# A change to a kernel

A Trainium2 kernel in raw Bass. Each change is traced through the code before it is run; then its result is given, and at the end why.

## The inputs

From the reference program:

~~~python
D_MODEL = 1024
BATCH = 1
SEQ = 128
DEPTH = 2
DEC_BATCH = 1
DEC_SEQ = 128
PAST_LEN = 128
GRID_W = 64
N_MIXERS = 2
EPS = 1e-6
D_RNN = 1280
LRU_BLOCKS = 16
LRU_BLOCK = D_RNN // LRU_BLOCKS
CONV_W = 4
CONV_LEFT = 2
LRU_C = 8.0
N_HEADS = 8
HEAD_DIM = 64
V_DIM = 2 * HEAD_DIM
QK_W = N_HEADS * 2 * HEAD_DIM
ROPE_PAIRS = HEAD_DIM // 4
ROPE_THETA = 10000.0
Q_BLOCK = 128
N_EXPERTS = 64
N_GROUPS = 8
TOPK_GROUPS = 4
TOP_K = 8
D_EXPERT = 256
D_SHARED = 256
ROUTED_SCALE = 2.5
kernel_name = 'hybrid_rglru_diffattn_moe_diffusion_step'
_drawn_inputs = setup_inputs
def setup_inputs(seed: int = 0) -> dict:
    key = jax.random.key(seed)
    ks = jax.random.split(key, 32)
    n_lru = (DEPTH + N_MIXERS - 1) // N_MIXERS
    n_attn = DEPTH // N_MIXERS
    D = D_MODEL
    def nrm(k, shape, scale):
        return jax.random.normal(k, shape, jnp.float32) * scale
    u = jax.random.uniform(ks[15], (n_lru, 2, D_RNN), jnp.float32, 0.9, 0.999)
    return {
        'x_prompt': nrm(ks[0], (BATCH, SEQ, D), 1.0),
        'x_sample': nrm(ks[1], (DEC_BATCH, DEC_SEQ, D), 1.0),
        'c': nrm(ks[2], (DEC_BATCH, D), 1.0),
        'state_lru': nrm(ks[3], (DEC_BATCH, n_lru, 2, D_RNN), 0.5),
        'cache_k': nrm(ks[4], (DEC_BATCH, n_attn, PAST_LEN, N_HEADS, 2 * HEAD_DIM), 1.0),
        'cache_v': nrm(ks[5], (DEC_BATCH, n_attn, PAST_LEN, N_HEADS, V_DIM), 1.0),
        'c_ctx': nrm(ks[6], (D,), 1.0),
        'mod_w': nrm(ks[7], (DEPTH, D, 6 * D), 0.5 * D ** -0.5),
        'mod_b': nrm(ks[8], (DEPTH, 6 * D), 0.02),
        'norm_g': 1.0 + nrm(ks[9], (DEPTH, 4, D), 0.05),
        'lru_w_in': nrm(ks[10], (n_lru, D, 2 * D_RNN), D ** -0.5),
        'lru_conv_w': nrm(ks[11], (n_lru, CONV_W, D_RNN), CONV_W ** -0.5),
        'lru_conv_b': nrm(ks[12], (n_lru, D_RNN), 0.02),
        'lru_gate_w': nrm(ks[13], (n_lru, 2, 2, LRU_BLOCKS, LRU_BLOCK, LRU_BLOCK), LRU_BLOCK ** -0.5),
        'lru_gate_b': nrm(ks[14], (n_lru, 2, 2, D_RNN), 0.1),
        'lru_lambda': jnp.log(u) - jnp.log1p(-u),
        'lru_w_out': nrm(ks[16], (n_lru, D_RNN, D), D_RNN ** -0.5),
        'attn_w_qkv': nrm(ks[17], (n_attn, D, 3 * QK_W), D ** -0.5),
        'attn_lambda': nrm(ks[18], (n_attn, 4, HEAD_DIM), 0.1),
        'attn_subln': 1.0 + nrm(ks[19], (n_attn, V_DIM), 0.05),
        'attn_w_o': nrm(ks[20], (n_attn, N_HEADS * V_DIM, D), (N_HEADS * V_DIM) ** -0.5),
        'moe_router': nrm(ks[21], (DEPTH, D, N_EXPERTS), D ** -0.5),
        'moe_router_bias': nrm(ks[22], (DEPTH, N_EXPERTS), 0.01),
        'moe_w_gate': nrm(ks[23], (DEPTH, N_EXPERTS, D, D_EXPERT), D ** -0.5),
        'moe_w_up': nrm(ks[24], (DEPTH, N_EXPERTS, D, D_EXPERT), D ** -0.5),
        'moe_w_down': nrm(ks[25], (DEPTH, N_EXPERTS, D_EXPERT, D), D_EXPERT ** -0.5),
        'shared_w_gate': nrm(ks[26], (DEPTH, D, D_SHARED), D ** -0.5),
        'shared_w_up': nrm(ks[27], (DEPTH, D, D_SHARED), D ** -0.5),
        'shared_w_down': nrm(ks[28], (DEPTH, D_SHARED, D), D_SHARED ** -0.5),
    }
def setup_inputs(seed=0):
    import zlib
    import numpy as np
    out = dict(_drawn_inputs(seed))
    spreads = {}
    factors = {}
    for name, (base, spread) in spreads.items():
        noise = np.random.default_rng([zlib.crc32(name.encode()), seed]).standard_normal(out[name].shape)
        drawn = base * np.exp(spread * noise) if base else spread * noise
        out[name] = __import__('jax').numpy.asarray(drawn.astype(out[name].dtype))
    for name, factor in factors.items():
        out[name] = (out[name] * factor).astype(out[name].dtype)
    return out
~~~

## The kernel

This version passes the check below. Parts that the changes do not touch are left out, as marked.

~~~python
import itertools
import math
from collections import namedtuple
from contextlib import ExitStack
import numpy as np
import concourse.bass as bass
from concourse import mybir
F32 = mybir.dt.float32
I32 = mybir.dt.int32
U32 = mybir.dt.uint32
BF16 = mybir.dt.bfloat16
ALU = mybir.AluOpType
ACT = mybir.ActivationFunctionType
AX = mybir.AxisListType.X
P = 128
NS = 2
T = NS * P
D = 1024
KD = D // P
# ... lines 20 to 25 left out
E = 64
# ... lines 27 to 30 left out
XITEMS = T * 8 // SLOTS
# ... lines 32 to 44 left out
SHARED_GATE, SHARED_UP, SHARED_DOWN = 4, 8, (12, 14)
MIDDLE = PASSES - len(BODY)
HALVED, EXTRAS = 5, 5
END_PLACES = (1, 2, 3)
FIRST_HALVES = 4
def column_ranks():
    big = iter(range(STATIC, STATIC + ROUNDS))
    mid = itertools.chain(range(RING, STATIC), range(STATIC + ROUNDS, E))
    lanes = [[(0, 2), (1, 2)], [(2, 2), (3, 2)]]
    n_mid = ROUNDS * (BODY.count("B") + 2 * BODY.count("A")) - (STATIC - RING)
    small = iter(range(STATIC + ROUNDS + n_mid, E))
    for _ in range(ROUNDS):
        for kind in BODY:
            if kind == "A":
                lanes.append([(next(mid), 2), (next(mid), 2)])
            elif kind == "B":
                lanes.append([(next(mid), 2), (next(small), 1), (next(small), 1)])
            else:
                lanes.append([(next(big), 3), (next(small), 1)])
    return [(rank, block) for places in lanes for rank, blocks in places for block in range(blocks)]
EPS = 1e-6
ROUTED = 2.5
BIG = 3.0e38
LAM0 = 0.8 - 0.6 * math.exp(-0.3)
SCALE = HD ** -0.5
SLOT = 6144
MB = 512
MODS = 24
N_EXPERT = (36, 112)
N_QKV, N_WO = 100, 106
QKV_ORDER = (0, 2, 4, 1, 3, 5)
EARLY = 4
FRONT = 16
MOD_ORDER = [0, 2, 1, 3] + list(range(4, MODS))
MOD_GROUPS = [(0, 2), (1, 3), tuple(range(4, 12)), (12, 13, 14, 15), (16, 17, 18), (19, 20), (21,), (22, 23)]
MOD_BANKS = (0, 7, 4, 5, 6, 7, 6, 7)
MOD_MOST = max(len(ms) for ms in MOD_GROUPS)
PROLOGUE = [("mod0", 0), ("mod2", 1), ("winA", 2), ("mod1", 3), ("mod3", 0), ("winB", 1), ("mod4", 0), ("mod5", 2),
            ("mod6", 1), ("mod7", 0), ("gel0", 2), ("gel1", 1), ("mod8", 0), ("mod9", 3), ("mod10", 0), ("wout0", 2),
            ("mod11", 3), ("mod12", 0), ("wout1", 1), ("mod13", 3), ("mod14", 2), ("mod15", 3)]
P_SLOT = dict(PROLOGUE)
P_VALUE = {name: 48 * [q for _, q in PROLOGUE[:i + 1]].count(place) for i, (name, place) in enumerate(PROLOGUE)}
GATE_BANKS = (0, 1, 2, 3, 7)
XM_BANKS = (6, 7, 2, 3)
FIRST_BANKS = (5, 5, 7, 7)
FIRST_SUMS = (0, 6)
Y_BANKS = (0, 2, 1, 3)
C_ID, C_TRI, C_ONE, C_IOTA, C_E, C_EPS, C_COS, C_SIN = 0, 128, 256, 384, 448, 449, 450, 514
C_SEL = 578
C_FOLD = C_SEL + NS * MOD_MOST
C_RANK = C_FOLD + E
C_PLACE = C_RANK + COLS
C_KEY = C_PLACE + COLS
C_STEP = C_KEY + 1
C_N = C_STEP + 4
def constants():
    c = np.zeros((P, C_N), np.float32)
    c[:, C_ID:C_ID + P] = np.eye(P)
    c[:, C_TRI:C_TRI + P] = np.triu(np.ones((P, P)))
    c[:, C_ONE:C_ONE + P] = 1.0
    c[:, C_IOTA:C_IOTA + 64] = np.arange(64)
    c[:, C_E] = np.arange(P)
    c[:, C_EPS] = EPS
    c[:, C_FOLD:C_FOLD + E] = np.tile(np.eye(E), (2, 1))
    for i in range(NS * MOD_MOST):
        c[i::32, C_SEL + i] = 1.0
    for i, (rank, block) in enumerate(column_ranks()):
        c[:, C_RANK + i], c[:, C_PLACE + i] = rank, -1.0 - 32 * block
    c[:, C_KEY] = E - 1 - np.arange(P)
    c[0:STATIC, C_KEY] = 1e5 * (STATIC - np.arange(STATIC))
    c[:, C_STEP:C_STEP + 4] = SLOTS * np.arange(4)
    pairs = HD // 4
    freqs = (10000.0 ** (-np.arange(pairs, dtype=np.float32) / pairs)).astype(np.float32)
    t = np.arange(P)
    ar = (t // 64).astype(np.float32)[:, None] * freqs
    ac = (t % 64).astype(np.float32)[:, None] * freqs
    c[:, C_COS:C_COS + HD] = np.concatenate([np.cos(ar), np.cos(ar), np.cos(ac), np.cos(ac)], 1)
    c[:, C_SIN:C_SIN + HD] = np.concatenate([-np.sin(ar), np.sin(ar), -np.sin(ac), np.sin(ac)], 1)
    return c
SEMAPHORES = """
shared_gate_loaded shared_up_loaded shared_down_loaded consts_loaded rows0_loaded rows_loaded x_loaded part0_loaded part1_loaded part2_loaded cache_loaded
slot0_loaded slot1_loaded slot2_loaded slot3_loaded
down0_loaded down1_loaded down2_loaded down3_loaded slot4_loaded slot5_loaded down4_loaded
gate0_loaded gate1_loaded gate_zeroed side_ready
vecs_turned vecs_ready cond_ready mod_summed mod_act mod_dve mod_done early_ready dve_step act_step
rms_in xn_ready xT_turned hT_dve hT_act end_gate_loaded gains_ready rows_turned rows_copied gains_stored gains_loaded
# ... lines 131 to 137 stand in the diff
sc_done nm_ready p_ready w_ready wt_turned wt_ready pv_done o_copied o_squared o_rms o_normed oT_turned
oT_act oT_dve caches_stored outputs_stored
""".split()
PAIR_SEMAPHORES = """
s_ready gathered xg_act xg_dve gu_done silu_ready h_ready h_turned hT_ready down_done
o_act o_dve wT_turned wT_ready scattered
""".split()
PLAN_DVE = {"keys_ready": 1, "cols_ready": 2, "nb_ready": 3, "m_cols_ready": 4}
PLAN_PE = {"keys_spread": 1, "ids_done": 2, "gate_done": 3, "hi_done": 4, "table_done": 5}
PLAN_PE.update({f"gate_done_{p}": 5 + p for p in range(1, HALVED + 1)})
PLAN_PE["extra_done"] = 6 + HALVED
PLAN_STEPS = len(PLAN_PE)
SEMAPHORES += PAIR_SEMAPHORES[:-1] + [f"x{L}_{n}" for L in (0, 1) for n in ["loaded"] + PAIR_SEMAPHORES]
class Steps:
    def __init__(self, eng, sem):
        self.eng, self.sem, self.n = eng, sem, 0
    def keep(self, ins):
        ins.then_inc(self.sem, 1)
        self.n += 1
    def settle(self):
        self.eng.wait_ge(self.sem, self.n)
def slot_value(n):
    start = 48 * [q for _, q in PROLOGUE].count(n % RING)
    expert = [e for n0 in N_EXPERT for e in range(n0, n0 + RING * GATE_LOADS)]
    halved = [n0 + RING * (GATE_LOADS - 1) + q for n0 in N_EXPERT for q in END_PLACES] + \
        list(range(N_EXPERT[1], N_EXPERT[1] + FIRST_HALVES))
    whole = tuple(range(N_QKV, N_QKV + 6)) + tuple(range(N_WO, N_WO + 4))
    return start + sum(16 if m in halved else 32 if m in expert else 48 if m in whole else 0 for m in range(n % RING, n + 1, RING))
def trunk(nc, a, outs, gains):
    y_prompt, y_sample, new_state, new_k, new_v = outs
    ctx = ExitStack()
    with ctx:
        def sb(name, shape, dt=F32):
            return ctx.enter_context(nc.sbuf_tensor(name, shape, dt))
        sem = {name: ctx.enter_context(nc.semaphore(name)) for name in SEMAPHORES}
        s = namedtuple("Signals", SEMAPHORES)(**sem)
        extra = [namedtuple("Extra", ["loaded"] + PAIR_SEMAPHORES)(
            *[sem[f"x{L}_{n}"] for n in ["loaded"] + PAIR_SEMAPHORES]) for L in (0, 1)]
        ring = sb("ring", [P, RING, SLOT])
        con = sb("con", [P, C_N])
        x = sb("x", [P, NS, D])
        hT = sb("hT", [P, KD, T])
        ggb = sb("ggb", [P, NS, D])
        diag = sb("diag", [P, 16, P])
        junk = sb("junk", [P, D])
        rows = sb("rows", [P, 4, P])
        vecs = sb("vecs", [P, 4, P])
        condT = sb("condT", [P, KD, 30 + NS * MOD_MOST])
# ... lines 186 to 189 left out
        sq = sb("sq", [P, 2, T])
# ... lines 191 to 194 left out
        PS = ctx.enter_context(nc.psum_tensor("PS", [P, 8, 512], F32))
        ident, tri, ones = con[:, C_ID:C_ID + P], con[:, C_TRI:C_TRI + P], con[:, C_ONE:C_ONE + P]
        iota, ecol, epsc = con[:, C_IOTA:C_IOTA + 64], con[:, C_E:C_E + 1], con[:, C_EPS:C_EPS + 1]
# ... lines 198 to 207 left out
                    v = v.rearrange("p (a b) -> p a b", a=shape[0])
                if len(shape) == 3:
                    v = v.rearrange("p (a b c) -> p a b c", a=shape[0], b=shape[1])
                return v
        c = Carve()
        xc = c(KR, T)
        gel = xc
        xpad_flat = c(KR * NS * 132)
        xpad = xpad_flat.rearrange("p (c s t) -> p c s t", c=KR, s=NS)
        Q = xpad_flat[:, 0:KR * T].rearrange("p (c t) -> p c t", c=KR)
        mrow_early = W[:, c.at:c.at + EARLY * MB].rearrange("p (b n) -> p b n", b=EARLY)
        RA0, IU0 = c(KR, T), c(KR, T)
        gates_fwd, gates_bwd = W[:, c.at:c.at + 2 * KR * T], ring[:, 3, 0:2 * KR * T]
        RA1, IU1 = c(KR, T), c(KR, T)
        RAs, IUs = [RA0, RA1], [IU0, IU1]
        G_STORES = [v.rearrange("p (g c w n) -> p g c w n", g=4, c=5, w=2) for v in (gates_fwd, gates_bwd)]
        ggb_flat = ggb[:, :, :].rearrange("p s n -> p (s n)")
        Qs = [[Q[:, k, :] for k in range(KR)],
              [ggb_flat[:, k * T:(k + 1) * T] for k in range(KD)]
              + [junk[:, k * T:(k + 1) * T] for k in range(KR - KD)]]
        sides = [ring[:, 2 - half, 5120:5120 + 3 * T].rearrange("p (c t) -> p c t", c=3) for half in range(2)]
        mrow_late, mrow_last = (ring[:, q, 4096:6144].rearrange("p (b n) -> p b n", b=4) for q in (0, 3))
        both16 = sb("both16", [P, P])
        sp = both16[:, 0:12 * KR].rearrange("p (i n) -> p i n", i=6)
        hl = sb("hl", [P, 2, KR])
        hlT = rows[0:2 * KR, 1, :]
        c = Carve()
        parts = [junk[:, :].bitcast(BF16), c(D).bitcast(BF16), c(D).bitcast(BF16)]
        xg, hE, hT2 = c(KD, P), c(F), c(2, P)
        wT32 = c(NS * P)
        c(D // 2 - NS * P)
        S = [c(P).bitcast(BF16).rearrange("p (s n) -> p s n", s=NS) for _ in range(2)]
        wT = [c(P).bitcast(BF16) for _ in range(2)]
        wslot = c(8)
        posL, com3 = c(ITEMS, NS), c(3 * ITEMS * NS // 2).bitcast(BF16).rearrange("p (s e q) -> p s e q", s=NS, q=3)
        com_rest = c(NS, COLS)
        x_down_w = W[:, c.at:c.at + F * D // P]
        shg, shh = c(2, T), c(2, T)
        scores, sel, masked, rep, mask, comb, pp = (c(NS, E) for _ in range(7))
        gtop = c(NS, NG, 8)
        gsc, gm8, idxf, gmask = c(NS, NG), c(NS, 8), c(NS, 8), c(NS, NG)
        eq = c(NS, NG, TOPG)
        wsum = c(NS, 2)
        nb = c(1, 16)
        M, Mx, bM = c(COLS), c(XITEMS), c(XITEMS)
        key, above = c(E), c(E)
# ... lines 254 to 260 stand in the diff
        sh_in_w = ggb[:, :, :].rearrange("p s n -> p (s n)").rearrange("p (k f) -> p k f", k=KD)
        x_gate_w, x_up_w = (v.rearrange("p a n -> p (a n)") for v in (ggb[:, :, :], hT[:, :, :]))
        sh_down_w = hT[:, :, :].rearrange("p k t -> p (k t)").rearrange("p (c n) -> p c n", c=2)
        orest = diag_flat[:, 0:D]
        oparts = [diag_flat[:, D:D + D // 2].bitcast(BF16), diag_flat[:, D + D // 2:2 * D].bitcast(BF16),
                  rows[:, :, :].rearrange("p i n -> p (i n)").bitcast(BF16)]
        ident16, minus16 = both16[:, 0:P // 2].bitcast(BF16), both16[:, P // 2:P].bitcast(BF16)
        idx = sb("idx", [P, NS, 8], U32)
        xtab = xtab_place.bitcast(I32)
        X_IDS, X_COUNT = COLS, COLS + XITEMS
        c = Carve()
        qkv = c(3, NS, D)
        kv_c = c(2, D)
        qT, kT = c(H, NS, P), c(H, 3, P)
        ot = qkv[:, 0]
        oT = hT
        rope = junk[:, 512:1024]
        pr_flat = W[:, c.at:c.at + 2 * D]
        pr = c(2, 4, T)
        sst = sq[:, :, :].rearrange("p a t -> p (a t)")[:, 0:160].rearrange("p (a h c) -> p a h c", a=5, h=16)
        def as_rows(v):
            return v.rearrange("(k p) -> k p", p=P)
        ROW_SOURCES = [
            (0, 64, KD, as_rows(a["c_ctx"])), (0, 72, KD, as_rows(a["c"][0])),
            (0, 0, 64, a["norm_g"].rearrange("i j (k p) -> (i j k) p", p=P)),
            (1, 0, 96, a["mod_b"].rearrange("i (m p) -> (i m) p", p=P)),
            (2, 0, 4 * KR, a["lru_conv_w"][0].rearrange("j (k p) -> (j k) p", p=P)),
            (2, 40, KR, as_rows(a["lru_conv_b"][0])),
            (2, 50, 4 * KR, a["lru_gate_b"][0].rearrange("d g (k p) -> (d g k) p", p=P)),
            (2, 90, 2 * KR, a["lru_lambda"][0].rearrange("d (k p) -> (d k) p", p=P)),
            (3, 0, 2 * KR, a["state_lru"][0, 0].rearrange("d (k p) -> (d k) p", p=P)),
            (3, 20, 1, a["attn_subln"])]
        ROW_FIRST = 3
        ROW_REST = len(ROW_SOURCES) - ROW_FIRST
        ROW_LOADS = ROW_REST + 2
        lam_flat = lamrow[:, :, :].rearrange("p a d -> p (a d)")
        GAIN_ROWS = [(0, 32, rows[0:32, 0, :]), (32, 16, lam_flat[0:16, 0:P]), (48, 16, lam_flat[0:16, P:2 * P])]
        GAIN_BANKS = (4, 6, 1)
        router_w = sq[:, :, :].rearrange("p a t -> p (a t)").rearrange("p (k e) -> p k e", k=KD)
        ROW_TILES = [(80, 0), (96, 80), (110, 176), (21, 286)]
        GATE_DMAS = 20
        def conv_w(t, c):
            return vecs[:, 2, t * KR + c:t * KR + c + 1]
        def conv_b(c):
            return vecs[:, 2, 40 + c:41 + c]
        def gate_bias(dg, c):
            return vecs[:, 2, 50 + dg * KR + c:51 + dg * KR + c]
# ... lines 308 to 349 left out
        def mod_copied(eng, g):
            if g < DVE_GROUPS:
                eng.wait_ge(s.mod_dve, g + 2)
            else:
                eng.wait_ge(s.mod_act, g - DVE_GROUPS + 1)
# ... lines 355 to 419 left out
        def _(eng):
# ... lines 421 to 481 left out
            def extra_loads(L):
                xs = extra[L]
                eng.wait_ge(s.sh_summed, 4 * L + 4)
# ... lines 485 to 493 left out
            def moe_loads(L, first):
                for e, free in first:
                    eng.wait_ge(*free)
                    if e == "router":
                        eng.dma_start(router_w, a["moe_router"][L].rearrange("(k p) n -> p k n", p=P))\
# ... lines 499 to 523 left out
                for p in range(REFILLS):
                    if p == SHARED_GATE + 1:
                        eng.wait_ge(s.sh_summed, 4 * L + 1)
                        load_shared_in(sh_in_w, a["shared_w_up"][L], s.shared_up_loaded)
                    if p == SHARED_UP + 1:
                        eng.wait_ge(s.sh_summed, 4 * L + 2)
# ... lines 530 to 707 left out
        def _(eng):
            def mm(out, lhsT, rhs, first, last):
                return eng.matmul(out, lhsT, rhs, start=first, stop=last, skip_group_check=True)
# ... lines 711 to 734 left out
            def sum_mod(m):
# ... lines 736 to 745 left out
                at = NS * (MOD_MOST - 1 - i)
# ... lines 747 to 751 left out
            def turn_mods(group):
                mod_copied(eng, group)
# ... lines 754 to 756 left out
                for i in range(4):
                    out = PS[:, bank, first:first + step * len(ms)].rearrange("p (m n) -> p m n", n=step)
                    ins = mm(out[:, :, 2 * i:2 * i + 2], MOD_ROWS[group][:, i * P:(i + 1) * P],
                             con[:, C_SEL:C_SEL + NS * len(ms)].rearrange("p (m s) -> p m s", s=NS), True, True)
                ins.then_inc(s.mod_done, 1)
            def win(part, c, k0=0, k1=4):
# ... lines 763 to 767 left out
                for k in range(k0, k1):
                    first, last = part == "A" and k == 0 and c % 2 == 0, part == "B" and k == 3
                    ins = mm(PS[:, c // 2, c % 2 * T:(c % 2 + 1) * T], w[:, k, c * P:(c + 1) * P],
                             hT[:, 4 * "AB".index(part) + k, :], first, last)
                if c == KR - 1 and k1 == 4 or part == "B" and c % 2:
                    ins.then_inc(s.win_done, 1)
            def gelu_in(c):
# ... lines 775 to 780 left out
                for k in range(KD):
                    ins = mm(PS[:, GATE_BANKS[c % 5], 0:T], w[:, k, c % 5 * P:(c % 5 + 1) * P], hT[:, k, :],
                             k == 0, k == KD - 1)
                ins.then_inc(s.win_done, 1)
            def gate(i):
# ... lines 786 to 796 left out
                mm(PS[:, GATE_BANKS[i % 5], 0:T], store[:, 2 * g + half, cc, 0, :], xc[:, c, :], True, False)
                mm(PS[:, GATE_BANKS[i % 5], 0:T], store[:, 2 * g + half, cc, 1, :], near, False, True)\
# ... lines 799 to 803 left out
            def sum_first(m, half):
# ... lines 805 to 810 left out
                at = NS * (MOD_MOST - 1 - i)
# ... lines 812 to 818 left out
            def turn_first(half):
# ... lines 820 to 822 left out
                for i in (2 * half, 2 * half + 1):
                    ins = mm(out[:, :, 2 * i:2 * i + 2], MOD_ROWS[0][:, i * P:(i + 1) * P],
                             con[:, C_SEL:C_SEL + 2 * NS].rearrange("p (m s) -> p m s", s=NS), True, True)
# ... lines 826 to 878 left out
            for i in range(3 * KR, 4 * KR):
                gate(i)
            sum_mod(8)
            for c in range(5):
                gelu_in(c)
            sum_mod(9)
            for c in (5, 7, 9):
                gelu_in(c)
                if c < 9:
                    gelu_in(c + 1)
                    sum_mod(c // 2 + 8)
            turn_mods(2)
            eng.wait_ge(s.gelu_ready, KR)
            sum_mod(12)
            def wout(st, first, end):
                for c in range(first, end):
                    loaded(eng, f"wout{c // 5}")
                    eng.wait_ge(s.yT_ready, c + 1)
                    w = ring_view(f"wout{c // 5}", 5, D)
                    for half in range(2):
                        ins = mm(PS[:, 2 * st + half, :], gel[:, c, st * P:(st + 1) * P],
                                 w[:, c % 5, half * 512:(half + 1) * 512], c == 0, c == KR - 1)
                    if st == 1 and c == 4:
                        ins.then_inc(s.wout_half, 1)
                    if c == KR - 1:
                        ins.then_inc(s.mixer_done, 1)
            wout(0, 0, 5)
            eng.wait_ge(s.state_ready, 1)
            eng.wait_ge(s.gains_ready, 2)
            eng.transpose(PS[0:2 * KR, 6, 0:P], hl[:, :, :].rearrange("p d c -> p (d c)"), ident)\
               .then_inc(s.rows_turned, 1)
            turn_gains(0)
            wout(0, 5, KR)
            sum_mod(13)
            wout(1, 0, 8)
            norm_turn(1, 0)
            norm_turn(1, 1)
            loaded(eng, "wout1")
            eng.wait_ge(s.yT_ready, KR)
            for half in range(2):
                for c in (8, 9):
                    ins = mm(PS[:, 2 + half, :], gel[:, c, P:2 * P],
                             ring_view("wout1", 5, D)[:, c - 5, half * 512:(half + 1) * 512], False, c == KR - 1)
                ins.then_inc(s.mixer_done, 1)
            eng.wait_ge(s.rows_copied, 2)
            sum_mod(14)
            sum_mod(15)
# ... lines 926 to 934 stand in the diff
            router(0, 0)
            norm_turn(1, 2)
            norm_turn(1, 3)
            turn_mods(3)
            norm_done(1)
            def gather(sg_, j, Sb, ready=None):
                eng.wait_ge(sg_.s_ready, j + 1 if ready is None else ready)
                for half in range(2):
                    for i in range(4):
                        k = half * 4 + i
                        for part in range(3):
                            for st in range(NS):
                                ins = mm(PS[:, 6 + half, i * P:(i + 1) * P],
                                         parts[part][:, st * D + k * P:st * D + (k + 1) * P], Sb[:, st, :],
                                         part + st == 0, part + st == 3)
                    ins.then_inc(sg_.gathered, 1)
            def gate_up(sg_, j, places, wait_loaded, within=None):
                eng.wait_ge(sg_.xg_act, j + 1)
                eng.wait_ge(sg_.xg_dve, j + 1)
                wait_loaded()
                for k in range(KD):
                    for lo, n, q in places:
                        w = gate_place(q).rearrange("p (m k f) -> p k m f", m=2, k=KD)
                        ins = mm(PS[lo:lo + n, 6, :].rearrange("p (m f) -> p m f", m=2),
                                 xg[:, k, lo:lo + n], w[:, k], k == 0, k == KD - 1)
                    if within and k == 2:
                        within()
                ins.then_inc(sg_.gu_done, 1)
            def half_gate_up(j, half, places, done, within=None):
                for k in range(KD):
                    for lo, n, q in places:
                        at = 2048 * half + F * k
                        ins = mm(PS[lo:lo + n, 6, F * half:F * (half + 1)], xg[:, k, lo:lo + n],
                                 gate_place(q)[:, at:at + F], k == 0, k == KD - 1)
                    if within and k == 3:
                        within()
                if done:
                    ins.then_inc(done, 1)
            def turn_hidden(sg_, j):
                eng.wait_ge(sg_.h_ready, j + 1)
                for fc in range(2):
                    ins = eng.transpose(PS[:, 7, fc * P:(fc + 1) * P], hE[:, fc * P:(fc + 1) * P], ident)
                ins.then_inc(sg_.h_turned, 1)
            def down(sg_, j, places, wait_loaded):
                eng.wait_ge(sg_.hT_ready, j + 1)
                wait_loaded()
                for half in range(2):
# ... lines 982 to 1009 left out
            def moe(L):
                def pass_gate_up(p):
                    j = L * PASSES + p
                    def wait_loaded():
                        for q, times in gate_turn(p):
                            first_ = slot_value(N_EXPERT[L] + q) if q < RING else 32 * ((GATE_LOADS - 1) * L + 1)
                            eng.wait_ge(sem[f"slot{q}_loaded"], times * 32 + first_)
                    if p > HALVED:
                        gate_up(s, j, lanes(p, GATE_SLOTS), wait_loaded)
                        return
                    eng.wait_ge(s.xg_act, j + 1)
                    eng.wait_ge(s.xg_dve, j + 1)
                    wait_loaded()
                    half_gate_up(j, 0, lanes(p, GATE_SLOTS), s.plan_pe)
                    half_gate_up(j, 1, lanes(p, GATE_SLOTS), s.gu_done)
                def pass_down(p):
                    def wait_loaded():
                        for q, times in down_turn(p):
                            first_ = 16 * ((DOWN_LOADS if q < RING else DOWN_LOADS - 1) * L + 1)
                            eng.wait_ge(sem[f"down{q}_loaded"], times * 16 + first_)
                    down(s, L * PASSES + p, lanes(p, DOWN_SLOTS), wait_loaded)
                n = 2 * L + 1
                if L:
                    sum_mod(21)
                    sum_mod(22)
                    turn_mods(6)
                    sum_mod(23)
                    for b in range(4):
                        norm_turn(n, b)
                    eng.wait_ge(s.hT_dve, 2 * n + 2)
                    eng.wait_ge(s.hT_act, 2 * n + 2)
                    router(1, 0)
                    norm_done(n)
                router(L, 1).then_inc(s.router_summed, 1)
                def turn_plain(b):
                    st, half = divmod(b, 2)
                    for i in range(4):
                        k = half * 4 + i
                        ins = eng.matmul(PS[:, XM_BANKS[b], i * P:(i + 1) * P], hT[:, k, st * P:(st + 1) * P], ident,
                                         start=i == 0, stop=i == 3, is_transpose=True, skip_group_check=True)
                    ins.then_inc(s.xm_turned, 1)
                def shared_in(w, bank, fc, first=0, end=KD):
                    for k in range(first, end):
                        ins = mm(PS[:, bank, fc * T:(fc + 1) * T], w[:, k, fc * P:(fc + 1) * P], hT[:, k, :],
                                 k == 0, k == KD - 1)
                    return ins
                def rest_in_bank(part, b):
                    eng.wait_ge(s.xm_act, 12 * L + 4 * part + b + 1)
# ... lines 1058 to 1068 stand in the diff
                    turn_plain(b)
                for b in range(4):
                    rest_in_bank(0, b)
                if L:
                    turn_mods(7)
                for b in range(4):
                    rest_in_bank(1, b)
                eng.wait_ge(s.mask_ready, L + 1)
                mm(PS[:, 4, 0:E], tri, mask[:, 0, :], True, True)
                mm(PS[:, 4, E:2 * E], ones, mask[:, 0, :], True, False)
                mm(PS[:, 4, E:2 * E], tri, mask[:, 1, :], False, True)
                mm(PS[0:E, 5, 0:1], mask[:, 0, :], ones[:, 0:1], True, False)
                mm(PS[0:E, 5, 0:1], mask[:, 1, :], ones[:, 0:1], False, True).then_inc(s.ranks_done, 1)
                eng.wait_ge(s.xm_act, 12 * (L + 1))
                gather(s, L * PASSES, S[0])
                eng.wait_ge(s.plan_dve, PLAN_DVE["keys_ready"] + 4 * L)
                mm(PS[0:E, 3, 64:128], ones[0:E, 0:E], key[0:E, :], True, True).then_inc(s.plan_pe, 1)
                eng.wait_ge(s.pos_ready, L + 1)
                turn_slots(s, 0, L * PASSES, 0)
                def list_experts():
                    eng.wait_ge(s.plan_dve, PLAN_DVE["cols_ready"] + 4 * L)
                    mm(PS[0:1, 3, 128:128 + COLS], ecol[0:E, :], M[0:E, :], True, True).then_inc(s.plan_pe, 1)
                eng.wait_ge(s.xg_act, L * PASSES + 1)
                eng.wait_ge(s.xg_dve, L * PASSES + 1)
                for q in range(2):
                    eng.wait_ge(sem[f"slot{q}_loaded"], slot_value(N_EXPERT[L] + q))
                if L:
                    eng.wait_ge(s.halves_loaded, 16 * FIRST_HALVES)
                half_gate_up(L * PASSES, 0, lanes(0, GATE_SLOTS), s.plan_pe, list_experts)
                half_gate_up(L * PASSES, 1, lanes(0, GATE_SLOTS), s.gu_done)
                def plan_spread():
                    for st in range(NS):
                        eng.transpose(PS[0:E, 4, st * P:(st + 1) * P], pp[:, st, :], ident)
                        ins = eng.transpose(PS[0:E, 4, 256 + st * P:256 + (st + 1) * P], comb[:, st, :], ident)
                    ins.then_inc(s.ppT_turned, 1)
                    eng.wait_ge(s.plan_dve, PLAN_DVE["nb_ready"] + 4 * L)
                    eng.wait_ge(s.xtable_ready, 2 * L + 1)
                    mm(PS[0:E, 3, 8:9], tri[0:E, 0:E], nb[0:E, 0, 4:5], True, True)
                    mm(PS[0:1, 3, 16:17], nb[0:E, 0, 4:5], ones[0:E, 0:1], True, True).then_inc(s.plan_pe, 1)
                def plan_table():
                    eng.wait_ge(s.ppT_ready, L + 1)
                    for st in range(NS):
                        at = st * 2 * COLS
                        mm(PS[:, 2, at:at + COLS], ppT[0:E, st * P:(st + 1) * P], M[0:E, :], True, True)
                        ins = mm(PS[:, 2, at + COLS:at + 2 * COLS], combT[0:E, st * P:(st + 1) * P],
                                 M[0:E, :], True, True)
                    ins.then_inc(s.plan_pe, 1)
                def plan_extras():
                    eng.wait_ge(s.plan_dve, PLAN_DVE["m_cols_ready"] + 4 * L)
# ... lines 1118 to 1124 left out
                def shared_down(st):
                    eng.wait_ge(s.shared_down_loaded, 16 * (L + 1))
                    eng.wait_ge(s.sh_h, L + 1)
# ... lines 1128 to 1131 left out
                    ins.then_inc(s.sh_summed, 1)
                def shared_into_hidden(loaded_):
                    eng.wait_ge(loaded_, 16 * (L + 1))
                    shared_in(sh_in_w, 4, 0)
                    shared_in(sh_in_w, 4, 1).then_inc(s.sh_summed, 1)
                def one_pass(p):
# ... lines 1138 to 1177 left out
                    if p == SHARED_GATE:
                        eng.wait_ge(s.sh_silu, L + 1)
                    if p == SHARED_UP:
                        eng.wait_ge(s.sh_h, L + 1)
# ... lines 1182 to 1235 left out
            def project(pos, st, first, end):
# ... lines 1237 to 1241 left out
                for k in range(first, end):
                    ins = mm(PS[:, (2 * pos + st) % 4 if pos < 3 else st, :], hT[:, k, st * P:(st + 1) * P], w[:, k, :],
# ... lines 1244 to 1263 left out
            def score(u):
# ... lines 1265 to 1276 left out
                for hh in range(2):
                    h = h0 + hh
                    for comp in range(2):
# ... lines 1280 to 1282 left out
                        ins = mm(PS[:, score_bank(u) + comp, hh * T:hh * T + P * (st + 1)],
# ... lines 1284 to 1354 left out
            mod_copied(eng, 4)
# ... lines 1356 to 1420 left out
        def _(eng):
            act = Steps(eng, s.act_step)
            eng.dma_start(con[:, :], a["constants"]).then_inc(s.consts_loaded, 16)
# ... lines 1424 to 1433 left out
            def input_of(n, b, first=0, end=4):
                st, half = divmod(b, 2)
                eng.wait_ge(s.xT_turned, 4 * n + ((0, 2, 1, 3)[b] if n == 0 else b) + 1)
                for i in range(first, end):
                    k = half * 4 + i
                    ins = eng.activation(hT[:, k, st * P:(st + 1) * P], PS[:, norm_bank(n, b), i * P:(i + 1) * P],
# ... lines 1440 to 1442 left out
            def load_sigmoid():
                act.settle()
                act.keep(eng.activation(stat[:, 0, 0:1], epsc, ACT.Sigmoid))
# ... lines 1446 to 1495 left out
            def copy_mods(group):
                eng.wait_ge(s.mod_summed, mod_at(MOD_GROUPS[group][-1]) + 1)
                eng.copy(MOD_ROWS[group], PS[:, MOD_BANKS[group], :]).then_inc(s.mod_act, 1)
            eng.wait_ge(s.vecs_ready, 2)
            eng.activation(condT[:, :, NS * (MOD_MOST - 1):NS * MOD_MOST].rearrange("p k s -> p s k"),
# ... lines 1501 to 1514 left out
            for c in range(KR // 2):
                eng.wait_ge(s.win_done, 2 + c)
                eng.copy(xpad[:, 2 * c:2 * c + 2, :, 2:130],
                         PS[:, c, :].rearrange("p (c s t) -> p c s t", c=2, s=NS)).then_inc(s.xr_ready, 1)
            def sigmoids(g, d):
                for c in range(KR):
                    i = (2 * d + g) * KR + c
                    eng.wait_ge(s.gate_summed, i + 1)
                    eng.activation((RAs, IUs)[g][d][:, c, :], PS[:, GATE_BANKS[i % 5], 0:T], ACT.Sigmoid,
# ... lines 1524 to 1536 left out
            def gelus(first, end):
                for c in range(first, end):
                    eng.wait_ge(s.win_done, 1 + KR // 2 + c + 1)
                    eng.wait_ge(s.ix_ready, KR + c + 1)
                    eng.activation(gel[:, c, :], PS[:, GATE_BANKS[c % 5], 0:T], ACT.Gelu_apprx_tanh).then_inc(s.gelu_ready, 1)
            sigmoids(0, 0)
            sigmoids(1, 0)
            eng.wait_ge(s.xc_ready, KR)
            decays(0)
            sigmoids(0, 1)
            sigmoids(1, 1)
            decays(1)
            roots(0)
            roots(1)
            gelus(0, 5)
            gelus(5, 9)
            copy_mods(2)
            gelus(9, KR)
            eng.wait_ge(s.u_ready, 2 * KR)
            rms_of_y()
            rms_of_x(1, 0)
            input_of(1, 1)
            rms_of_second_y()
            rms_of_x(1, 1)
            eng.wait_ge(s.rms_in, 4)
            load_sigmoid()
            copy_mods(3)
            input_of(1, 3)
            def silu(sg_, j):
                eng.wait_ge(sg_.gu_done, j + 1)
                eng.activation(sg, PS[:, 6, 0:F], ACT.Silu).then_inc(sg_.silu_ready, 1)
            def copy_hidden(sg_, j):
                eng.wait_ge(sg_.h_turned, j + 1)
                eng.copy(hT2.rearrange("p f n -> p (f n)"), PS[:, 7, 0:F]).then_inc(sg_.hT_ready, 1)
            def copy_gathered(sg_, j):
                eng.wait_ge(sg_.gathered, 2 * j + 1)
                eng.copy(xg[:, 0:4, :].rearrange("p k n -> p (k n)"), PS[:, 6, :]).then_inc(sg_.xg_act, 1)
            def copy_down(sg_, j):
                for half in range(2):
                    eng.wait_ge(sg_.down_done, 2 * j + half + 1)
                    eng.copy(oparts[0][:, half * 512:(half + 1) * 512], PS[:, 4 + half, :]).then_inc(sg_.o_act, 1)
                eng.wait_ge(sg_.o_dve, 3 * j + 2)
                eng.copy(oparts[1], orest).then_inc(sg_.o_act, 1)
            def copy_half_down(sg_, j):
                eng.wait_ge(sg_.down_done, 2 * j + 1)
                eng.copy(orest[:, 0:512], PS[:, 4, :]).then_inc(sg_.o_act, 3)
            def moe(L):
                n = 2 * L + 1
                if L:
                    norm_in(n)
                    copy_mods(7)
# ... lines 1588 to 1596 stand in the diff
                    eng.copy(part_rows(0, b), bank_rows(b)).then_inc(s.xm_act, 1)
                for part in (1, 2):
                    for b in range(4):
                        eng.wait_ge(s.xm_rest, 8 * L + 4 * (part - 1) + b + 1)
                        eng.copy(part_rows(part, b), bank_rows(b)).then_inc(s.xm_act, 1)
                act.settle()
                act.keep(eng.activation(stat[:, 0, 0:1], epsc, ACT.Silu))
                copy_gathered(s, L * PASSES)
                def shared_silu():
                    eng.wait_ge(s.sh_summed, 4 * L + 1)
                    eng.activation(shg.rearrange("p c t -> p (c t)"), PS[:, 4, :], ACT.Silu).then_inc(s.sh_silu, 1)
                def copy_plan():
                    eng.wait_ge(s.ppT_turned, L + 1)
                    act.keep(eng.copy(ppT[0:E, :], PS[0:E, 4, 0:T]))
                    eng.copy(combT[0:E, :], PS[0:E, 4, T:2 * T]).then_inc(s.ppT_ready, 1)
                def group(it, last, first=False, drained=False):
                    for i in range(2):
                        j = L * PASSES + it * 2 + i
                        silu(s, j)
                        copy_hidden(s, j)
                        if first and i == 0:
                            copy_plan()
                        if isinstance(it, int) and it * 2 + i == SHARED_GATE:
                            shared_silu()
                        if not ((last or drained) and i == 1):
                            copy_gathered(s, j + 1)
                        if last and i == 1:
                            copy_half_down(s, j)
                        else:
                            copy_down(s, j)
                group(0, False, True)
                for it in range(1, SHARED_GATE // 2 + 1):
                    group(it, False)
                with eng.Fori(SHARED_GATE // 2 + 1, MIDDLE // 2 - 1) as it:
                    group(it, False)
                group(MIDDLE // 2 - 1, False, drained=True)
                xs = extra[L]
                eng.wait_ge(s.xtable_ready, 2 * L + 2)
                count = eng.value_load(xtab[0:1, X_COUNT:X_COUNT + 1], min_val=0, max_val=XITEMS)
                def extra_item(i):
                    copy_gathered(xs, i)
                    eng.wait_ge(xs.gu_done, i + 1)
                    eng.activation(hE[0:64, :].rearrange("p (c q) -> p q c", c=2),
                                   PS[0:64, 6, 0:F].rearrange("p (q c) -> p q c", c=2), ACT.Silu)\
                       .then_inc(xs.silu_ready, 1)
                    eng.wait_ge(xs.down_done, i * 2 + 1)
                    eng.copy(orest[0:64, 0:512], PS[0:64, 4, :]).then_inc(xs.o_act, 3)
# ... lines 1644 to 1651 left out
            def copy_projected(pos):
                j = QKV_ORDER[pos]
                eng.wait_ge(s.qkv_summed, 2 * pos + 1)
                eng.copy(qkv[:, j // 2, 0, j % 2 * 512:(j % 2 + 1) * 512], PS[:, 2 * pos % 4 if pos < 3 else 0, :])\
                   .then_inc(s.qkv_act, 1)
            def copy_turned(g):
                eng.wait_ge(s.qk_turned, g + 1)
                eng.copy(TURNS[g][1], PS[:, 2 + g % 2, :].rearrange("p (h t) -> p h t", h=4)).then_inc(s.qkT_act, 1)
            def exps(u):
# ... lines 1661 to 1664 left out
                for i in range(4):
                    hh, comp = divmod(i, 2)
                    ins = eng.activation(pr[:, u % 2, i, 0:n],
                                         PS[:, score_bank(u) + comp, hh * T:hh * T + n], ACT.Exp,
# ... lines 1669 to 1673 left out
            def copy_weights(u):
# ... lines 1675 to 1678 left out
                eng.copy(wmT[:, u % 2, 0:n], PS[:, 6, 0:n]).then_inc(s.wt_ready, 1)
# ... lines 1680 to 1744 left out
        def _(eng):
# ... lines 1746 to 1752 left out
            def input_of(n, b, first=0, end=4):
                st, half = divmod(b, 2)
                eng.wait_ge(s.xT_turned, 4 * n + ((0, 2, 1, 3)[b] if n == 0 else b) + 1)
                for i in range(first, end):
                    k = half * 4 + i
                    ins = eng.tensor_scalar(hT[:, k, st * P:(st + 1) * P], PS[:, norm_bank(n, b), i * P:(i + 1) * P],
# ... lines 1759 to 1985 left out
            def hidden(sg_, j):
                eng.wait_ge(sg_.silu_ready, j + 1)
                eng.wait_ge(sg_.wT_ready, 5 * j + 5)
                eng.scalar_tensor_tensor(out=hE.rearrange("p (c q) -> p c q", c=2),
                                         in0=sg.rearrange("p (q c) -> p c q", c=2), scalar=wslot[:, 0:1],
# ... lines 1991 to 2015 left out
            def route(L):
                eng.wait_ge(s.scores_ready, L + 1)
                dve.keep(eng.tensor_tensor(sel, scores, bc(bias[:, L, :], 1, NS), ALU.add))
# ... lines 2019 to 2055 left out
                dve.keep(eng.tensor_tensor(comb, scores, mask, ALU.mult))
# ... lines 2057 to 2063 left out
            def moe(L):
# ... lines 2065 to 2078 left out
                def shared_hidden():
                    eng.wait_ge(s.sh_silu, L + 1)
                    eng.wait_ge(s.sh_summed, 4 * L + 2)
                    eng.tensor_tensor(shh.rearrange("p c t -> p (c t)"), shg.rearrange("p c t -> p (c t)"), PS[:, 4, :],
                                      ALU.mult).then_inc(s.sh_h, 1)
# ... lines 2084 to 2096 left out
                dve.keep(eng.scalar_tensor_tensor(out=nb[0:E, 0, 8:9], in0=PS[0:E, 5, 0:1], scalar=float(E),
                                                  in1=con[0:E, C_KEY:C_KEY + 1], op0=ALU.mult, op1=ALU.add))
# ... lines 2099 to 2114 left out
                eng.tensor_scalar(M[0:E, :], con[0:E, C_RANK:C_RANK + COLS], nb[0:E, 0, 9:10], None, ALU.is_equal)\
# ... lines 2116 to 2123 left out
                dve.keep(eng.tensor_scalar(nb[0:E, 0, 0:4], con[0:E, C_STEP:C_STEP + 4], nb[0:E, 0, 7:8], None,
# ... lines 2125 to 2151 left out
                def spread_table():
                    table = PS[:, 2, 0:4 * COLS].rearrange("p (s w e) -> p w s e", s=NS, w=2)
                    eng.wait_ge(s.plan_pe, PLAN_PE["table_done"] + PLAN_STEPS * L)
                    dve.keep(eng.tensor_tensor(posL[:, 2 * STATIC:COLS, :].rearrange("p e s -> p s e"),
                                               table[:, 0, :, 2 * STATIC:],
                                               bc(con[:, C_PLACE + 2 * STATIC:C_PLACE + COLS], 1, NS), ALU.add))
# ... lines 2158 to 2205 left out
                def extra_item(i):
# ... lines 2207 to 2225 left out
                    eng.tensor_copy(sg[:, 0:P].rearrange("p (f n) -> p f n", f=2), turned_[:, :, 1, :]).then_inc(xs.hT_ready, 1)
                    eng.wait_ge(xs.hT_ready, i * 3 + 1)
                    for m in range(2):
                        eng.tensor_tensor(hT2[:, :, 64 * m:64 * m + 64], turned_[:, :, 0, :], sg[:, 0:P].rearrange("p (f n) -> p f n", f=2), ALU.mult)\
# ... lines 2230 to 2241 left out
            def rope_in_place(w, half):
# ... lines 2243 to 2245 left out
                sn = con[:, C_SIN:C_SIN + HD].rearrange("p (a b j) -> p a b j", a=2, b=2)
# ... lines 2247 to 2251 left out
                dve.keep(eng.tensor_tensor(src, src, bc(con[:, C_COS:C_COS + HD], 1, H), ALU.mult))
# ... lines 2253 to 2298 left out
            def copy_o(u):
                st, h0 = unit(u)
                eng.wait_ge(s.pv_done, u + 1)
                eng.tensor_copy(ot[:, st, h0 * P:h0 * P + T], PS[:, 7, 0:T]).then_inc(s.o_copied, 1)
# ... lines 2303 to 2315 left out
            def scale_o(half):
                eng.wait_ge(s.oT_turned, 2 * half + 2)
                eng.tensor_scalar(oT[:, 4 * half:4 * half + 4, P:T],
# ... lines 2319 to 2382 left out
def kernel(**inputs):
# ... lines 2384 to 2386 left out
    arrays = {name: np.ascontiguousarray(inputs[name]) for name in _INS}
# ... lines 2388 to 2394 left out
~~~

## The check

Each version is built for the chip and then run in the instruction-level simulator with its race detector on. The run must end, and the outputs must be finite and agree with the reference within bounds. A version can fail by a data race, a semaphore race, a deadlock, NaN or inf, wrong values, a read of memory that it has not written, or a refusal by the build. The simulator fills memory that was never written with NaN and refuses most reads of bytes that still belong to an earlier tile. The race detector takes semaphore waits and drains, with what follows from them, as order. Queue order serves between TensorE's matmuls and transposes, except in the row-tile case below; on another engine it does not order a compute instruction's write after an earlier compute instruction's read, whatever the distance. It also counts as data races, when nothing orders them, two engines on one PSUM bank and 32-partition quadrant, reads included; two matmuls from different row tiles of one tiling mode into one bank and quadrant; and two Pool instructions in which different Q7 cores both read or both write the same 16 partitions, the cores being counted from each operand's start partition. A wait on an engine's compute instruction covers its earlier compute instructions. Most reads of SBUF or PSUM bytes last written under another tensor's name are refused, padding included.

## Change 1, to the kernel above

~~~diff
--- before.py
+++ after.py
@@ -131,7 +131,7 @@
 win_done gelu_ready xr_ready xc_ready gate_summed gates_ready tanh_exp_done q_ready m_ready
 ix_ready u_ready exps_done decay_ready yT_ready wout_half mixer_done
 state_ready router_loaded halves_loaded rms_out x_new
-logits_done scores_ready xm_turned xm_act xm_rest sh_summed sh_silu sh_h router_summed router_copied
+scores_ready xm_turned xm_act xm_rest sh_summed sh_silu sh_h router_summed
 mask_ready ranks_done pos_ready plan_dve plan_pe ppT_turned ppT_ready
 xtable_ready
 y_done qkv_summed qkv_act qkv_dve roped qk_turned qkT_act qkT_dve
@@ -254,7 +254,6 @@
         xtab_place = c(COLS + XITEMS + 8)
         ppT, combT = c(T), c(T)
         sg = c(F)
-        logitsT = sg
         place4 = c(SLOT)
         place5 = W[:, 15440:15440 + 4096]
         diag_flat = diag[:, :, :].rearrange("p i n -> p (i n)")
@@ -926,9 +925,8 @@
             def router(L, st):
                 eng.wait_ge(s.router_loaded, 16 * (L + 2))
                 for k in range(KD):
-                    g = k % 2 * E
-                    ins = mm(PS[g:g + E, 4, st * P:(st + 1) * P], router_w[:, k, :], hT[:, k, st * P:(st + 1) * P],
-                             k < 2, k >= KD - 2)
+                    ins = mm(PS[:, 4, st * E:(st + 1) * E], hT[:, k, st * P:(st + 1) * P], router_w[:, k, :],
+                             k == 0, k == KD - 1)
                 return ins
             eng.wait_ge(s.hT_dve, 4)
             eng.wait_ge(s.hT_act, 4)
@@ -1058,11 +1056,6 @@
                     mm(bank_rows(b), minus16, part_rows(part, b), False, False).then_inc(s.xm_rest, 1)
                 if L:
                     turn_plain(0)
-                eng.wait_ge(s.router_copied, L + 1)
-                for st in range(NS):
-                    ins = mm(PS[:, 5, st * E:(st + 1) * E], logitsT[:, st * P:(st + 1) * P],
-                             con[:, C_FOLD:C_FOLD + E], True, True)
-                ins.then_inc(s.logits_done, 1)
                 if not L:
                     eng.wait_ge(s.early_ready, 5)
                 for b in range(L, 4):
@@ -1588,9 +1581,7 @@
                 eng.wait_ge(s.router_summed, L + 1)
                 if L:
                     eng.wait_ge(s.caches_stored, 48)
-                eng.copy(logitsT, PS[:, 4, 0:T]).then_inc(s.router_copied, 1)
-                eng.wait_ge(s.logits_done, L + 1)
-                eng.activation(scores, PS[:, 5, 0:NS * E].rearrange("p (s e) -> p s e", s=NS), ACT.Sigmoid)\
+                eng.activation(scores, PS[:, 4, 0:NS * E].rearrange("p (s e) -> p s e", s=NS), ACT.Sigmoid)\
                    .then_inc(s.scores_ready, 1)
                 for b in range(4):
                     eng.wait_ge(s.xm_turned, 4 * L + b + 1)
~~~

### Trace

1. The diff by hunks.
   - Semaphores: `logits_done` and `router_copied` are dropped.
   - Carve: the alias `logitsT = sg` is dropped; `sg` stays.
   - PE `router`: the output moves from `PS[g:g+E, 4, st*P:(st+1)*P]` (two 64-row halves) to `PS[:, 4, st*E:(st+1)*E]`; the operands swap and the flags become `k == 0`, `k == KD - 1`.
   - PE `moe`: the wait on `router_copied` and the two fold matmuls into bank 5 are removed, with the `logits_done` increment.
   - ACT `moe`: the copy from bank 4 and the wait on `logits_done` go; the sigmoid reads `PS[:, 4, 0:NS * E]`.

2. Shapes of the new matmul. lhsT is `hT[:, k, st*P:(st+1)*P]`, 128 x 128; rhs is `router_w[:, k, :]`, 128 x 64. lhsT.T @ rhs is 128 tokens x 64 experts, fitting `PS[:, 4, st*E:(st+1)*E]`, 256 bytes per partition. For st=0 this is columns 0 to 63, for st=1 columns 64 to 127, both inside the 2 KiB bank. All operands are fp32. This matches `scores` viewed as (s, e).

3. Does the start flag of st=1 destroy the st=0 sums? The k=0 matmul of st=1 clears the written bits of the whole bank over all four quadrants. By the Trainium skill's PSUM page only the bits are cleared, not the data, and the st=0 group ended at k=7. Its columns keep their values. Each group overwrites at k=0 and adds for k=1 to 7. The old code summed even and odd k apart and folded them with two identities; the new sum is mathematically the same, with only fp32 rounding changed.

4. Does the sigmoid have its data? ACT waits `router_summed >= L + 1`, which `router(L, 1).then_inc` raises on the last matmul. Matmuls complete in program order, so router(L, 0) is covered as well. The ACT wait on `caches_stored` 48 for L=1 still precedes the `scores` write.

5. Bank 4 after the sigmoid. The removed wait used to keep PE off bank 4 until ACT had copied it. The next printed PE write there is `mm(PS[:, 4, 0:E], tri, mask[:, 0, :], ...)`, behind `mask_ready >= L + 1`. DVE makes the mask in `route`, which first waits `scores_ready`, raised by the sigmoid. That chain closes bank 4. The rank matmuls into bank 5, `PS[0:E, 5, 0:1]`, sit behind the same wait.

6. The removed `eng.wait_ge(s.router_copied, L + 1)` carried more than bank 4: it covered every earlier ACT instruction. What did ACT issue just before? For L=1: `norm_in(n)`, `copy_mods(7)`, then the `router_summed` wait and the copy. `copy_mods(7)` is `eng.copy(MOD_ROWS[group], PS[:, MOD_BANKS[group], :])`. `MOD_BANKS` is (0, 7, 4, 5, 6, 7, 6, 7), so index 7 is bank 7, all 128 partitions.

7. What does PE write after the removed wait? First L=1: `turn_plain(0)`, then `for b in range(L, 4): turn_plain(b)`, so b = 1, 2, 3. `XM_BANKS` is (6, 7, 2, 3): b=0 is bank 6, b=1 bank 7, b=2 bank 2, b=3 bank 3. Thus `turn_plain(1)` writes `PS[:, 7, 0:512]`, the same bank and quadrants that `copy_mods(7)` reads. Before the change the wait for `router_copied >= 2` stood between `turn_plain(0)` and `turn_plain(1)`.

8. Does another wait order the two? PE in L=1, from the start:
   - `sum_mod(21)`, `sum_mod(22)`, `turn_mods(6)`, `sum_mod(23)`. `turn_mods(6)` waits for the copy of group 6, not of group 7.
   - Four `norm_turn(3, b)`, then `hT_dve` and `hT_act` >= 8. ACT's part of norm 3 is in `norm_in(3)`, which comes before `copy_mods(7)`; a wait on an instruction covers earlier ones, not later ones.
   - `router(1, 0)`, whose printed wait is `router_loaded`; `norm_done(3)`, whose body is left out. It is also called as `norm_done(1)`, and from its name it concerns the norm input.
   - `router(1, 1)`, `turn_plain(0)`, neither with a printed ACT wait.
   - `if not L: eng.wait_ge(s.early_ready, 5)` is skipped when L=1.
   - `turn_plain(1)` then writes bank 7 with no wait.

9. Does `turn_mods(7)` help? It calls `mod_copied(eng, 7)` and so waits for this ACT copy, but it stands after all the `turn_plain` calls and after `rest_in_bank(0, b)`. Those calls' waits on `xm_act` also come after the bank 7 write. ACT's own waits run the other way: `copy_mods(7)` needs `mod_summed` for module 23, which orders the sum before the copy but says nothing of a later PE write.

10. Could it be harmless in time? The eight router matmuls and four transposes may outlast the ACT copy, but that is duration, not order. If the write came first, `MOD_ROWS[7]` would take transposed activations, and simultaneous access to one bank and quadrant is the collision described in the Trainium skill's PSUM page. The race detector asks for a semaphore chain, and none is printed.

11. L=0 for comparison. `copy_mods(7)` is not issued there. ACT's `copy_mods(3)` reads bank 6, and `turn_mods(3)` waits for it before `moe(0)`. `turn_plain(0)` to `turn_plain(3)` run behind `early_ready >= 5`, whose increments are left out. Nothing in the removed lines is shown to be needed there.

12. Remaining places. `sg` is still written by `silu` and read by `hidden`; no printed reader of `logitsT` remains. `C_FOLD` still exists and is merely unused, keeping the offsets. No wait remains on a dropped semaphore in the printed code, and no wait was added, so no cycle appears.

13. Weighing: the arithmetic, shapes and flags of the new router hold, and bank 4 is closed by `mask_ready`. The lost order in layer 1 between ACT's `copy_mods(7)` read of bank 7 and PE's `turn_plain(1)` write of bank 7 is open on the printed lines. The reserve is the unseen bodies of `norm_turn` and `norm_done`. The forecast is a data race on PSUM bank 7.

Verdict before the run: it fails with a data race (chance of passing: 8 in 100).

### Result

The version failed with a data race.

~~~text
PsumBankConflict: PSUM bank conflict (core 0): PE WRITE(PS) and the earlier Activation READ(PS) both use PSUM bank 7, partitions 0-31, and nothing orders them: the earlier instruction is Activation instruction #443 and engine PE is only synchronized with Activation instructions through #442.
Prior Instruction I-13830 : ACT TensorCopy wait:S[mod_summed]>=24 out=[dt.float32@W_set+14336:[[19536, 128], [1, 512]]] in=[dt.float32@PS_set+3584:[[4096, 128], [1, 512]]]  update:S[mod_act]++1
Current Instruction I-9243 :  PE Matmult out=[dt.float32@PS_set+3584:[[4096, 128], [1, 128]]] in=[dt.float32@con_set:[[871, 128], [1, 128]], dt.float32@hT_set+1024:[[2048, 128], [1, 128]]] start_tensor_calc=True stop_tensor_calc=False is_transpose=True tile_size=(128, 128) tile_position=(0, 0) 
~~~

## Trying a fix

Steps 6 to 8 found it: I-13830, Activation #443, is `copy_mods(7)` reading bank 7, and I-9243 is the first transpose of `turn_plain(1)`; PE has waited only through #442. The repair needs `mod_copied(eng, 7)` between `turn_plain(0)` and `turn_plain(1)`.

~~~diff
--- before.py
+++ after.py
@@ -1057,4 +1057,5 @@
                 if L:
                     turn_plain(0)
+                    mod_copied(eng, 7)
                 if not L:
                     eng.wait_ge(s.early_ready, 5)
~~~

The wait counts the `mod_act` increment of the copy itself, so PE writes bank 7 only after ACT has read it, and earlier ACT instructions are covered too. No cycle appears: the copy needs `mod_summed` 24, and `sum_mod(23)` precedes the wait. The remaining risk is an order in left-out lines that rested on ACT's `caches_stored` wait, or expert choices moved by the new rounding; both seem small. Chance of passing: 88 in 100.

The patched version passed the check.

The run confirms that the wait removes the conflict on bank 7 and that nothing else in the check fails; the patched version was not run on a chip. The patch cures the fault with no more order than the bank needs. The wait could also stand just before `turn_plain(0)`; where it is placed, `turn_plain(0)` stays ahead of it, and the new router is kept whole.

## Why change 1 failed

Two engines that touch one PSUM bank and quadrant need a semaphore chain between them. The rule comes from the message and from the Trainium skill's PSUM page: the chip does not arbitrate such a pair. Before the change, the copy of the logits, issued after `copy_mods(7)`, carried that order. The pair could collide on hardware too; whether the accesses overlap in time there was not tested.

The trace in hindsight. Steps 6 to 9 decided it: they found the removed wait, both users of bank 7 and the late `turn_mods(7)`.

Step 11 is false in "ACT's `copy_mods(3)` reads bank 6": `MOD_BANKS[3]` is 5. This does not affect the finding.

Step 8 left open the hidden body of `norm_done`; the message settles that nothing there orders the pair. Step 11's view of layer 0 rested partly on unseen `early_ready` increments; the patched version adds no wait there and passes.

To carry over. When a change removes a semaphore handshake between two engines, list every earlier instruction of the signalling engine that the wait also covered, and check the bytes and the PSUM banks and quadrants those instructions touch against the waiting engine's later reads and writes that no other wait orders.
